# A change to a kernel

A Trainium2 kernel in raw Bass. Each change is traced through the code before it is run; then its result is given, and at the end why.

## The inputs

From the reference program:

~~~python
D_MODEL = 2048
BATCH = 1
SEQ = 256
DEPTH = 2
D_MIX = D_MODEL
D_POOL = D_MIX // 2
POOL_WINDOWS = (2, 4, 8, 16)
N_POOL_GROUPS = len(POOL_WINDOWS)
POOL_C = D_POOL // N_POOL_GROUPS
N_HEADS = 8
NOPE_DIM = 128
ROPE_DIM = 64
V_DIM = 128
D_ATT = N_HEADS * V_DIM
Q_LORA = D_MODEL // 4
KV_LORA = D_MODEL // 4
ROPE_THETA = 10000.0
Q_BLOCK = 128
D_IN = D_POOL + Q_LORA + KV_LORA + ROPE_DIM
D_FF = 5632
CONV_W = 3
PLE_DIM = 256
EPS = 1e-6
kernel_name = 'hybrid_pool_mla_convffn_ple'
_drawn_inputs = setup_inputs
def setup_inputs(seed: int = 0) -> dict:
    key = jax.random.key(seed)
    ks = jax.random.split(key, 24)
    f32 = jnp.float32
    def nrm(k, shape, fan_in):
        return jax.random.normal(k, shape, f32) * (fan_in ** -0.5)
    def gain(k, shape):
        return 1.0 + 0.02 * jax.random.normal(k, shape, f32)
    return {
        'x': jax.random.normal(ks[0], (BATCH, SEQ, D_MODEL), f32),
        'p': jax.random.normal(ks[1], (DEPTH, BATCH, SEQ, PLE_DIM), f32),
        'positions': jnp.broadcast_to(jnp.arange(SEQ, dtype=jnp.int32), (BATCH, SEQ)),
        'norm_mix_g': gain(ks[2], (DEPTH, D_MODEL)),
        'w_in': nrm(ks[3], (DEPTH, D_MODEL, D_IN), D_MODEL),
        'pool_w': nrm(ks[4], (DEPTH, N_POOL_GROUPS, POOL_C, POOL_C), POOL_C),
        'pool_scale': gain(ks[5], (DEPTH, D_POOL)),
        'q_norm_g': gain(ks[6], (DEPTH, Q_LORA)),
        'w_uq': nrm(ks[7], (DEPTH, Q_LORA, N_HEADS * (NOPE_DIM + ROPE_DIM)), Q_LORA),
        'kv_norm_g': gain(ks[8], (DEPTH, KV_LORA)),
        'w_ukv': nrm(ks[9], (DEPTH, KV_LORA, N_HEADS * (NOPE_DIM + V_DIM)), KV_LORA),
        'w_out': nrm(ks[10], (DEPTH, D_MIX, D_MODEL), D_MIX),
        'norm_ffn_g': gain(ks[11], (DEPTH, D_MODEL)),
        'w_up': nrm(ks[12], (DEPTH, D_MODEL, 2 * D_FF), D_MODEL),
        'conv_w': nrm(ks[13], (DEPTH, CONV_W, D_FF), CONV_W),
        'conv_b': 0.01 * jax.random.normal(ks[14], (DEPTH, D_FF), f32),
        'w_down': nrm(ks[15], (DEPTH, D_FF, D_MODEL), D_FF),
        'norm_ple_g': gain(ks[16], (DEPTH, D_MODEL)),
        'w_ple': nrm(ks[17], (DEPTH, PLE_DIM, D_MODEL), PLE_DIM),
        'w_ple_gate': nrm(ks[18], (DEPTH, D_MODEL, D_MODEL), D_MODEL),
        'final_norm_g': gain(ks[19], (D_MODEL,)),
    }
def setup_inputs(seed=0):
    import zlib
    import numpy as np
    out = dict(_drawn_inputs(seed))
    spreads = {}
    factors = {'norm_mix_g': 3.844,
     'pool_scale': 3.944,
     'q_norm_g': 8.0,
     'kv_norm_g': 8.0,
     'norm_ffn_g': 3.499,
     'conv_b': 8.0,
     'norm_ple_g': 8.0,
     'final_norm_g': 2.917}
    for name, (base, spread) in spreads.items():
        noise = np.random.default_rng([zlib.crc32(name.encode()), seed]).standard_normal(out[name].shape)
        drawn = base * np.exp(spread * noise) if base else spread * noise
        out[name] = __import__('jax').numpy.asarray(drawn.astype(out[name].dtype))
    for name, factor in factors.items():
        out[name] = (out[name] * factor).astype(out[name].dtype)
    return out
~~~

## The kernel

This version passes the check below. Parts that the changes do not touch are left out, as marked.

~~~python
from contextlib import ExitStack
import numpy as np
import concourse.bass as bass
from concourse import mybir
P = 128
F32 = mybir.dt.float32
F32R = mybir.dt.float32r
I32 = mybir.dt.int32
ACT = mybir.ActivationFunctionType
ALU = mybir.AluOpType
POOL_WINDOWS = (2, 4, 8, 16)
HEADS, NOPE, ROPE, VDIM = 8, 128, 64, 128
# ... lines 13 to 17 left out
RAW_SLOTS = 4
# ... lines 19 to 22 left out
BLK = 512
LATE = (6, 6, 4)
T_BANKS = 4
# ... lines 26 to 33 left out
    kt = d_model // P
# ... lines 35 to 85 left out
def build(nc, x, p, positions, norm_mix_g, w_in, pool_w, pool_scale, q_norm_g, w_uq, kv_norm_g, w_ukv,
          w_out, norm_ffn_g, w_up, conv_w, conv_b, w_down, norm_ple_g, w_ple, w_ple_gate, final_norm_g, out):
    L, D, _ = w_in.shape
    S = x.shape[1]
# ... lines 90 to 93 left out
    TT = S // P
    plan = layer_plan(D, D_FF)
    N_BLK, UNITS, KT = plan["n_blk"], plan["units"], plan["kt"]
    CH, BL, JB = plan["chunk"], plan["block"], plan["job"]
    CHUNKS, BLOCKS, JOBS = plan["chunks"], plan["blocks"], plan["jobs"]
# ... lines 99 to 102 left out
    SCALE = float(NOPE + ROPE) ** -0.5
    LW = (LORA + ROPE) // 2
# ... lines 105 to 119 left out
    G_MIX, G_FFN, G_PLE = 0, KT, 2 * KT
    POOL_S = 3 * KT
# ... lines 122 to 127 left out
    ROWS_G = 3 * KT + PKT
    with ExitStack() as ctx:
        def sb(name, shape, dt=F32, scope=ctx):
            return scope.enter_context(nc.sbuf_tensor(name, shape, dt))
        def sem(name):
            return ctx.enter_context(nc.semaphore(name))
        sumsq = sb("sumsq", [P, TT, N_BLK])
        sumsq_lat = sb("sumsq_lat", [P, 2, TT])
        rstds = sb("rstds", [P, 6, TT])
        rstd = {n: rstds[:, i, :] for i, n in enumerate(("mix", "q", "kv", "ffn", "ple", "final"))}
        band_lo = sb("band_lo", [P, len(POOL_WINDOWS), 16], F32R)
# ... lines 139 to 145 stand in the diff
        ident = sb("ident", [P, P])
        mask = sb("mask", [P, 2 * P])
        band_hi = sb("band_hi", [P, len(POOL_WINDOWS), 3 * P], F32R)
        k_hi = sb("k_hi", [P, S], F32R)
# ... lines 150 to 152 left out
        prm_all = sb("prm_all", [P, L + 1, N_PRM])
        prm = prm_all[:, L, :]
        part = sb("part", [P, TT, 2])
        mean = sb("mean", [P, TT])
# ... lines 157 to 159 left out
        mx, nmx, psums, prec = (soft[:, i] for i in range(4))
        with ExitStack() as scope:
            rows_g = sb("rows_g", [ROWS_G, L, P], scope=scope)
            rows_c = [sb(f"rows_c{i}", [2 * FKT, L, P], scope=scope) for i in range(2)]
# ... lines 164 to 173 left out
        with ExitStack() as scope:
            with ExitStack() as early:
                lat = sb("lat", [P, 2, TT, BLK], scope=early)
                kr_tok = sb("kr_tok", [P, TT, P], scope=early)
                kr_in = sb("kr_in", [P, TT, ROPE], scope=early)
                kr_tmp = sb("kr_tmp", [P, 2, TT, ROPE // 2], scope=early)
                sq_lat = sb("sq_lat", [P, TT, BLK], scope=early)
            with ExitStack() as early:
                qr_tok = sb("qr_tok", [P, TT, BLK], scope=early)
                qr_tmp = sb("qr_tmp", [P, 2, BLK // 2], scope=early)
# ... lines 184 to 186 left out
            with ExitStack() as early:
                up_ = (sb("upool_hi", [P, TT, BLK], F32R, scope=early),
                       sb("upool_lo", [P, TT, BLK], F32R, scope=early))
            prob = sb("prob", [P, 2, 3 * P], scope=scope)
            pt = (sb("pt_hi", [P, 3 * P], F32R, scope=scope), sb("pt_lo", [P, 3 * P], F32R, scope=scope))
        with ExitStack() as scope:
# ... lines 193 to 197 left out
            gt = (sb("gt_hi", [P, 4, S], F32R, scope=scope), sb("gt_lo", [P, 4, S], F32R, scope=scope))
            p_tok = sb("p_tok", [P, TT, PLE], scope=scope)
            ppt = (sb("ppt_hi", [P, 2, S], F32R, scope=scope), sb("ppt_lo", [P, 2, S], F32R, scope=scope))
            sq_h = sb("sq_h", [P, TT, BLK], mybir.dt.bfloat16, scope=scope)
# ... lines 202 to 209 stand in the diff
        first_landed = sem("first_landed")
        slot_seen = sem("slot_seen")
        scores_seen = sem("scores_seen")
        hi_done = sem("hi_done")
        lo_done = sem("lo_done")
        w_used = sem("w_used")
        pair_ready = sem("pair_ready")
        acc_free = [sem(f"acc_free{i}") for i in range(2)]
# ... lines 218 to 226 left out
        fin_landed = sem("fin_landed")
        stored = sem("stored")
# ... lines 229 to 233 left out
        h_ready = sem("h_ready")
        sq_done = sem("sq_done")
# ... lines 236 to 269 left out
        g_lo = sem("g_lo")
        p_hi = sem("p_hi")
        ple_step = sem("ple_step")
        fin_done = sem("fin_done")
# ... lines 274 to 286 stand in the diff
            return m % HALF_SLOTS
        def span(m):
            i = m // 2 - CH["ckr"]
            n = LATE[i % len(LATE)] // 2 * LW if 0 <= i < 2 * len(LATE) else HALF
            return (m % 2) * n, n
        def block_ready(eng, l, b, v=None):
            base = l * (2 * CHUNKS) if v is None else l * (2 * CHUNKS) + v * UNIT_HALVES
            eng.wait_ge(w_used, base + (HALF_SLOTS + LAST[b] + 1))
        def halves_used(eng, l, m, v=None):
            base = l * (2 * CHUNKS) if v is None else l * (2 * CHUNKS) + v * UNIT_HALVES
            eng.wait_ge(w_used, base + (HALF_SLOTS + m + 1))
        def scalar_of(col):
            return prm[:, col:col + 1]
        def load_x(eng, j):
            cols = slice(j * BLK, (j + 1) * BLK)
            eng.dma_start(h[:, :, cols], x.rearrange("o (t p) n -> p (o t) n", p=P)[:, :, cols]).then_inc(
# ... lines 303 to 305 left out
        def _(sp):
            def load(l, c, pieces):
                slot = c % RAW_SLOTS
                sp.wait_ge(lo_done, 2 * CHUNKS * l + 2 * c + 2)
                sp.sem_inc(slot_seen, 1)
                src, width, shape = pieces
                dst = raw[:, slot, 0:width]
                if shape is not None:
                    dst = dst.rearrange("p (a b) -> p a b", b=shape)
                sp.dma_start(dst, src).then_inc(raw_landed[slot], 16)
            def load_first(l):
                sp.wait_ge(lo_done, 2 * CHUNKS * l + 2)
                sp.sem_inc(slot_seen, 1)
# ... lines 319 to 330 left out
            for l in range(L):
# ... lines 332 to 367 left out
                def load_at(l, c, before, pieces):
                    slot = c % RAW_SLOTS
                    sp.wait_ge(lo_done, 2 * CHUNKS * l + 2 * before + 2 * c + 2)
                    sp.sem_inc(slot_seen, 1)
                    src, width, shape = pieces
                    sp.dma_start(raw[:, slot, 0:width].rearrange("p (a b) -> p a b", b=shape),
                                 src).then_inc(raw_landed[slot], 16)
                c = gate_up(l, 0, c)
                with sp.Fori(1, UNITS) as u:
                    before = (u - 1) * UNIT_CHUNKS
                    n = c
                    for col in (0, D_FF):
                        for k in range(KT // 4):
# ... lines 381 to 389 left out
                for i in range(2):
                    load(l, c, (rows(w_ple, l, 0, 2, i * 2 * BLK, 2 * BLK), CHUNK, 2 * BLK))
                    c += 1
                    for j in (2 * i, 2 * i + 1):
                        for k in range(KT // 4):
                            load(l, c, square(w_ple_gate, l, k, j * BLK))
# ... lines 396 to 406 stand in the diff
            def step(ins):
                n[0] += 1
                ins.then_inc(pool_setup, 1)
# ... lines 410 to 413 left out
            for i, value in enumerate((1.0 / D, 1.0 / LORA, EPS, -0.5, 0.5)):
# ... lines 415 to 448 left out
            for c0, g in ((G_Q, q_norm_g), (G_KV, kv_norm_g)):
                pool.dma_start(prm_all[:, 0:L, c0:c0 + LKT], g.rearrange("l (p k) -> p l k", k=LKT)).then_inc(
# ... lines 451 to 462 left out
            def factor(done, src, dst, n_terms, step0, halved=False):
                k = 0
                pool.wait_ge(rstd_done, done + 1)
                if src.shape[-1] == N_BLK and len(src.shape) == 3:
                    pool.tensor_tensor(part[:, :, :], src[:, :, 0:2], src[:, :, 2:4], ALU.add).then_inc(rstd_step, 1)
                    pool.wait_ge(rstd_step, step0 + 1)
                    pool.tensor_tensor(mean[:, :], part[:, :, 0], part[:, :, 1], ALU.add).then_inc(rstd_step, 1)
                    pool.wait_ge(rstd_step, step0 + 2)
                    k, src = 2, mean[:, :]
                pool.tensor_tensor(mean[:, :], src, consts[:, n_terms, :], ALU.mult).then_inc(rstd_step, 1)
                pool.wait_ge(rstd_step, step0 + k + 1)
                pool.tensor_tensor(mean[:, :], mean[:, :], consts[:, C_EPS, :], ALU.add).then_inc(rstd_step, 1)
                pool.wait_ge(rstd_step, step0 + k + 2)
                ins = pool.tensor_tensor(dst[:, :], mean[:, :], consts[:, C_POWER, :], ALU.pow)
                if halved:
                    ins.then_inc(rstd_step, 1)
                    pool.wait_ge(rstd_step, step0 + k + 3)
                    ins = pool.tensor_tensor(dst[:, :], dst[:, :], consts[:, C_HALF, :], ALU.mult)
# ... lines 481 to 483 left out
            for l in range(L):
                pool.wait_ge(sq_done, TT * (3 * N_BLK * l + SQ + 2))
                factor(5 * l + 0, sumsq[:, :, :], rstd["mix"], C_D, STEPS * l)
                pool.wait_ge(sq_lat_done, 2 * TT * l + TT)
                factor(5 * l + 1, sumsq_lat[:, 0, :], rstd["q"], C_LORA, STEPS * l + 4)
# ... lines 489 to 491 left out
                factor(5 * l + 2, sumsq_lat[:, 1, :], rstd["kv"], C_LORA, STEPS * l + 6)
                pool.wait_ge(sq_done, TT * (3 * N_BLK * l + SQ + N_BLK + 2))
                factor(5 * l + 3, sumsq[:, :, :], rstd["ffn"], C_D, STEPS * l + 8)
                block_ready(pool, l, BL["ffn"])
                pool.dma_start(p_tok[:, :, :], p_v[bass.ds(l, 1)].rearrange("l p t n -> p (l t) n")).then_inc(
                    p_landed, 16)
                pool.wait_ge(g_hi, UNITS * l + UNITS)
                pool.tensor_tensor(xa[1][:, 0:4, :], conv[:, :, :], xa[0][:, 0:4, :].bitcast(F32),
# ... lines 500 to 514 stand in the diff
            for dst, a, b, op in ((part[:, :, 0], sumsq[:, :, 0], sumsq[:, :, 1], ALU.add),
                                  (part[:, :, 1], part[:, :, 0], sumsq[:, :, 2], ALU.add),
                                  (part[:, :, 0], part[:, :, 1], consts[:, C_D, :], ALU.mult),
                                  (part[:, :, 1], part[:, :, 0], consts[:, C_EPS, :], ALU.add)):
                pool.tensor_tensor(dst, a, b, op).then_inc(rstd_step, 1)
                k += 1
                pool.wait_ge(rstd_step, k)
            for t in range(TT):
                pool.wait_ge(fin_step, t + 1)
                pool.tensor_tensor(rstd["final"][:, t:t + 1], mean[:, t:t + 1], consts[:, C_POWER, t:t + 1],
                                   ALU.pow).then_inc(rstd_done, 1)
        @block.scalar
        def _(act):
            copy = nc.scalar.activation
            act.dma_start(rows_g[0:KT], norm_mix_g.rearrange("l (k p) -> k l p", p=P)).then_inc(mix_landed, 16)
            load_x(act, 0)
            for i, g in ((1, norm_ffn_g), (2, norm_ple_g)):
                act.dma_start(rows_g[KT * i:KT * (i + 1)], g.rearrange("l (k p) -> k l p", p=P)).then_inc(
# ... lines 533 to 535 left out
            def split(l, m):
                c = m // 2
                if m % (2 * CHUNKS) == 0:
                    act.wait_ge(first_landed, l * 16 + (m // (2 * CHUNKS) * 16 + 16))
                else:
                    act.wait_ge(raw_landed[c % RAW_SLOTS],
                                l * (CHUNKS // RAW_SLOTS * 16) + (c // RAW_SLOTS * 16 + 16))
                act.wait_ge(w_used, l * (2 * CHUNKS) + m + 1)
                at, n = span(m)
                copy(w_hi[:, half_of(m), 0:n], raw[:, c % RAW_SLOTS, at:at + n], ACT.Copy).then_inc(hi_done, 1)
            def steps(l, a, b):
                for m in range(a, b):
                    if l * (2 * CHUNKS) + m + AHEAD < L * (2 * CHUNKS):
                        split(l, m + AHEAD)
            act.sem_inc(sq_done, TT)
            def gained(l, job, dst, kt, gain, done):
                act.wait_ge(t_ready, turned(l, job))
                for i in range(2):
                    ins = copy(dst[0][:, kt + i, :], tps[:, job % T_BANKS, i * S:(i + 1) * S], ACT.Copy,
                               scale=scalar_of(gain + i))
# ... lines 556 to 564 left out
            def angles():
                act.wait_ge(dve_setup, DVE_REDUCED)
                copy(sin[:, :, :], red[:, 0], ACT.Sin).then_inc(act_setup, 1)
                copy(cos[:, :, :], red[:, 1], ACT.Sin).then_inc(act_setup, 1)
                copy(table_word[:, :], inv_freq[:, 0:1], ACT.Tanh)
            def squares(l, j, number):
                if number != 0:
                    act.wait_ge(h_ready, 3 * N_BLK * l + N_BLK + number)
                for t in range(TT):
                    if number == 0 and t == 0:
                        act.wait_ge(h_part, l + 1)
                    elif number == 0:
                        act.wait_ge(h_ready, 3 * N_BLK * l + N_BLK)
                    act.wait_ge(sq_done, TT * (3 * N_BLK * l + SQ + number) + t + 1)
                    copy(sq_h[:, t, :], h[:, t, j * BLK:(j + 1) * BLK], ACT.Square,
                         accum_out=sumsq[:, t, j:j + 1]).then_inc(sq_done, 1)
            def last_tanh(l, t):
                b = BL["ple"] + 2 * N_BLK - 1
                if t == 0:
                    act.wait_ge(first_rows, l + 1)
                    act.wait_ge(h_ready, 3 * N_BLK * l + N_BLK + 2 * N_BLK + N_BLK - 2)
                else:
                    block_ready(act, l, b)
                copy(sg[:, 1, t, :], acc[b % 2][:, t, :], ACT.Tanh, scale=rstd["ple"][:, t:t + 1]).then_inc(
                    acc_free[b % 2], 1)
            def whole(l, b, bank, dst, done):
                copy(dst, acc[b % 2][:, bank, :], ACT.Copy).then_inc(done, 1)
            for l in range(L):
# ... lines 593 to 615 left out
                def latent(i):
                    b = BL["cq"] + 2 * i
                    block_ready(act, l, b)
                    if i == 0:
                        act.wait_ge(rstd_done, 5 * l + 2)
                        for t in range(TT):
                            copy(lat[:, i, t, :], acc[b % 2][:, t, :], ACT.Copy,
                                 scale=rstd["mix"][:, t:t + 1]).then_inc(acc_free[b % 2], 1)
                    else:
                        for t in range(TT):
                            copy(kr_in[:, t, :], acc[b % 2][:, t, KVR:LW], ACT.Copy,
                                 scale=rstd["mix"][:, t:t + 1]).then_inc(kr_out, 1)
                        for t in range(TT):
                            copy(lat[:, i, t, LW:LORA], acc[b % 2][:, t, 0:KVR], ACT.Copy,
                                 scale=rstd["mix"][:, t:t + 1]).then_inc(acc_free[b % 2], 1)
                    for t in range(TT):
# ... lines 632 to 634 left out
                        copy(sq_lat[:, t, :], lat[:, i, t, :], ACT.Square,
                             accum_out=sumsq_lat[:, i, t:t + 1]).then_inc(sq_lat_done, 1)
# ... lines 637 to 645 left out
                for t in range(TT):
                    copy(lat[:, 1, t, 0:LW], acc[b % 2][:, t, 0:LW], ACT.Copy,
                         scale=rstd["mix"][:, t:t + 1]).then_inc(acc_free[b % 2], 1)
# ... lines 649 to 659 left out
                def pooled(i):
                    b = BL["pool"] + i
                    block_ready(act, l, b)
                    for t in range(TT):
                        copy(up_[0][:, t, :], acc[b % 2][:, t, :], ACT.Copy,
                             scale=rstd["mix"][:, t:t + 1]).then_inc(upool_hi, 1)
# ... lines 666 to 710 left out
                def pool_rows(n):
                    b = BL["poolw"] + n
                    block_ready(act, l, b)
                    for k in range(4):
                        kt = 4 * n + k
                        copy(xb[0][:, kt, :], acc[b % 2][:, k // 2, (k % 2) * S:(k % 2 + 1) * S], ACT.Copy,
                             scale=scalar_of(POOL_S + kt)).then_inc(ypool_hi, 1)
                for i in range(HEADS + 2):
# ... lines 719 to 728 left out
                    if i < HEADS:
                        act.wait_ge(s_ready, HEADS * l + i + 1)
                        copy(prob[:, i % 2, 0:P], prob[:, i % 2, 0:P], ACT.Exp, bias=nmx[:, i % 2, 0:1],
                             scale=SCALE, accum_out=psums[:, i % 2, 0:1])
                        copy(prob[:, i % 2, P:3 * P], prob[:, i % 2, P:3 * P], ACT.Exp, bias=nmx[:, i % 2, 1:2],
                             scale=SCALE, accum_out=psums[:, i % 2, 1:2]).then_inc(e_done, 1)
# ... lines 735 to 764 left out
                def unit(l, u, v, with_down):
# ... lines 766 to 781 left out
                    copy(gate_f[:, :, :], conv[:, :, :], ACT.Tanh, scale=0.5).then_inc(tanh_done, 1)
# ... lines 783 to 785 left out
                    copy(up_f[:, :, :], tps[:, :, S:2 * S], ACT.Copy).then_inc(up_lo, 1)
# ... lines 787 to 792 left out
                copy(xa[0][:, 0:4, :], conv[:, :, :], ACT.Copy).then_inc(g_hi, 1)
# ... lines 794 to 799 left out
                copy(ppt[0][:, :, :].rearrange("p a b -> p (a b)"), tps[:, JB["p"] % T_BANKS, :], ACT.Copy).then_inc(
# ... lines 801 to 803 left out
                def pw_out(i):
                    for k in range(2):
# ... lines 806 to 810 left out
                        for t in range(TT):
                            copy(pw[:, i, t, k * BLK:(k + 1) * BLK], acc[b % 2][:, t, :], ACT.Copy).then_inc(
                                acc_free[b % 2], 1)
                def gate_tanh(j):
# ... lines 815 to 819 left out
                    if j >= 2:
                        act.wait_ge(h_ready, 3 * N_BLK * l + N_BLK + 2 * N_BLK + j - 1)
                    for t in range(TT):
                        if j == N_BLK - 1:
                            last_tanh(l, t)
                        else:
                            copy(sg[:, j % 2, t, :], acc[b % 2][:, t, :], ACT.Tanh,
                                 scale=rstd["ple"][:, t:t + 1]).then_inc(acc_free[b % 2], 1)
# ... lines 828 to 847 left out
                if l < L - 1:
                    act.wait_ge(prm_ready, l + 3)
                    for i in range(4):
                        mix_job(l + 1, i)
                steps(l, e0 + 34, e0 + 36)
                squares(l + 1, 2, 3 - N_BLK)
# ... lines 854 to 879 stand in the diff
            def step(ins):
                n[0] += 1
                ins.then_inc(dve_setup, 1)
            def after():
                dve.wait_ge(dve_setup, n[0])
            dve.sem_inc(h_ready, N_BLK)
            dve.sem_inc(h_part, 1)
            dve.sem_inc(lo_done, 2 * RAW_SLOTS)
            dve.sem_inc(acc_free[0], 2)
# ... lines 889 to 894 left out
            dve.tensor_copy(prm[:, 0:KT], acc[1][:, 0, 0:KT]).then_inc(prm_ready, 1)
            dve.wait_ge(prm_ready, 1)
            def split(l, m, v=None):
                c = m // 2
                if v is None:
                    base = l * (2 * CHUNKS)
                else:
                    base = l * (2 * CHUNKS) + v * UNIT_HALVES
                dve.wait_ge(hi_done, base + (m + 1))
                dve.wait_ge(w_used, base + (m + 1))
                at, n = span(m)
                dve.tensor_tensor(w_lo[:, half_of(m), 0:n], raw[:, c % RAW_SLOTS, at:at + n],
                                  w_hi[:, half_of(m), 0:n].bitcast(F32), ALU.subtract).then_inc(lo_done, 1)
# ... lines 908 to 911 left out
            def lo(dst, src, hi, gain=None):
# ... lines 913 to 915 left out
            def gained(l, job, dst, kt, gain, hi_sem, value):
# ... lines 917 to 928 left out
            def angles():
# ... lines 930 to 945 left out
                parts = [6.28125]
# ... lines 947 to 966 left out
            for l in range(L):
# ... lines 968 to 1136 left out
                def add_block(l, b, j, v, finished):
                    block_ready(dve, l, b, v)
                    for t in range(TT):
                        hb = h[:, t, j * BLK:(j + 1) * BLK]
# ... lines 1141 to 1163 left out
                def unit(l, u, vv, with_down):
# ... lines 1165 to 1204 left out
                    dve.tensor_tensor(gate_f[:, :, :], *by_row(gate_f[:, :, :]), ALU.mult).then_inc(gate_step, 1)
                    go(10, 11)
                    dve.wait_ge(gate_step, 3 * UNITS * l + 3 * u + 3)
                    for ft in range(4):
                        dve.tensor_scalar(conv[:, ft, :], gate_f[:, ft, :], tap(2, ft),
                                          prm[:, bass.ds(4 * u + (BIAS + ft), 1)], ALU.mult,
                                          ALU.add).then_inc(conv_step, 1)
                    go(11, 12)
                    for ft in range(4):
                        dve.wait_ge(conv_step, c0 + (ft + 1))
                        dve.scalar_tensor_tensor(conv[:, ft, 1:S], gate_f[:, ft, 0:S - 1], tap(1, ft), conv[:, ft, 1:S],
                                                 ALU.mult, ALU.add).then_inc(conv_step, 1)
# ... lines 1217 to 1224 left out
                    dve.scalar_tensor_tensor(conv[:, :, :], gate_f[:, :, :], 1.0, conv[:, :, :], ALU.add,
                                             ALU.mult).then_inc(silu_done, 1)
                    go(15, 16)
                    dve.wait_ge(silu_done, 2 * UNITS * l + 2 * u + 1)
                    dve.tensor_tensor(conv[:, :, :], *by_row(conv[:, :, :]), ALU.mult).then_inc(silu_done, 1)
                    def gated():
                        dve.wait_ge(up_lo, UNITS * l + u + 1)
                        dve.tensor_tensor(up_f[:, :, :], tps[:, :, 0:S], up_f[:, :, :], ALU.add).then_inc(up_done, 1)
# ... lines 1233 to 1235 left out
                        dve.scalar_tensor_tensor(conv[:, :, :], up_f[:, :, :], 0.5, conv[:, :, :], ALU.mult,
                                                 ALU.mult).then_inc(g_done, 1)
                    def add_down(j):
# ... lines 1239 to 1242 left out
                        for t in range(TT):
                            hb = h[:, t, j * BLK:(j + 1) * BLK]
                            dve.tensor_tensor(hb, tps[:, 2 * (j - 2) + t, :], hb, ALU.add).then_inc(t_done, 1)
# ... lines 1246 to 1261 left out
                d0 = 2 * (CHUNKS - 4 * N_BLK - 2 - N_BLK)
                e0 = d0 + 2 * N_BLK
                bd = BL["ple"] - N_BLK
                def ple_job(j):
                    for i in (2 * j, 2 * j + 1):
                        gained(l, JB["ple_norm"] + i, xb, 2 * i, G_PLE + 2 * i, hT_hi, 3 * HJ * l + 2 * HJ + i + 1)
# ... lines 1268 to 1270 left out
                lo(two(ppt[1]), tps[:, JB["p"] % T_BANKS, :], two(ppt[0])).then_inc(t_done, P_JOBS)
                steps(l, d0 + 1, d0 + 2)
                for j in range(N_BLK):
                    add_block(l, bd + j, j, None, True)
# ... lines 1275 to 1292 stand in the diff
                        dve.wait_ge(acc_free[b % 2], BLOCKS * l + 2 * (b // 2 + 2))
                    if j % 2 == 0:
                        bp = BL["ple"] + 4 * (j // 2) + 1
                        dve.wait_ge(acc_free[bp % 2], BLOCKS * l + 2 * (bp // 2 + 2))
                    pj = slice((j % 2) * BLK, (j % 2 + 1) * BLK)
                    def opened(t):
                        sgt = sg[:, j % 2, t, :]
                        dve.scalar_tensor_tensor(sgt, sgt, 1.0, pw[:, j // 2, t, pj], ALU.add,
                                                 ALU.mult).then_inc(ple_step, 1)
                    def added(t):
                        hb = h[:, t, j * BLK:(j + 1) * BLK]
                        dve.wait_ge(ple_step, TT * N_BLK * l + TT * j + t + 1)
                        return dve.scalar_tensor_tensor(hb, sg[:, j % 2, t, :], 0.5, hb, ALU.mult, ALU.add)
                    if j < N_BLK - 1:
                        for t in range(TT):
# ... lines 1308 to 1323 stand in the diff
                steps(l, e0 + 12, e0 + 20)
                gate(1)
                steps(l, e0 + 20, e0 + 30)
                gate(2)
                steps(l, e0 + 30, e0 + 34)
                if l < L - 1:
                    dve.tensor_copy(prm, prm_all[:, l + 1, :]).then_inc(prm_ready, 1)
                    dve.wait_ge(prm_ready, l + 3)
                    for i in range(4):
# ... lines 1333 to 1340 stand in the diff
            pe.wait_ge(pool_setup, 9)
            for _ in range(WARM):
                pe.transpose(tps[:, T_BANKS - 1, 0:P], ident[:, :], ident[:, :])
            pe.wait_ge(mix_landed, 16)
            pe.transpose(acc[1][:, 0, 0:KT], rows_g[0:KT, 0, :], ident[0:KT, 0:KT]).then_inc(prm_t, 1)
            def three(dst, a_hi, a_lo, b_hi, b_lo, first, last):
                pe.matmul(dst, a_hi, b_hi, start=first, stop=False)
                pe.matmul(dst, a_lo, b_hi, start=False, stop=False)
                return pe.matmul(dst, a_hi, b_lo, start=False, stop=last)
            def halves(l, m, v=None):
                base = l * (2 * CHUNKS) + (2 * RAW_SLOTS + m + 1) if v is None else \
                    l * (2 * CHUNKS) + v * UNIT_HALVES + (2 * RAW_SLOTS + m + 1)
                pe.wait_ge(lo_done, base)
                return w_hi[:, half_of(m), :], w_lo[:, half_of(m), :]
            def free_acc(l, b, v=None):
                if v is None:
                    pe.wait_ge(acc_free[b % 2], BLOCKS * l + 2 * (b // 2 + 1))
                else:
                    pe.wait_ge(acc_free[b % 2], BLOCKS * l + ACC_UNIT * v + 2 * (b // 2 + 1))
            def square_half(l, m, b, x, kt, first, last, v=None):
                hi, lo = halves(l, m, v)
                if first:
                    free_acc(l, b, v)
                for k in range(2):
                    cols = slice(k * BLK, (k + 1) * BLK)
                    for t in range(TT):
                        tok = slice(t * P, (t + 1) * P)
                        ins = three(acc[b % 2][:, t, :], x[0][:, kt + k, tok], x[1][:, kt + k, tok], hi[:, cols],
                                    lo[:, cols], first and k == 0, last and k == 1)
                ins.then_inc(w_used, 1)
            def square_halves(l, m, b, x, a, z, v=None):
                for i in range(a, z):
                    square_half(l, m + i, b, x, 2 * i, i == 0, i == KT // 2 - 1, v)
# ... lines 1374 to 1378 left out
            def block_split(l, b, v=None):
                if v is None:
                    pe.wait_ge(acc_free[b % 2], BLOCKS * l + 2 * (b // 2 + 2))
                else:
                    pe.wait_ge(acc_free[b % 2], BLOCKS * l + ACC_UNIT * v + 2 * (b // 2 + 2))
# ... lines 1384 to 1403 left out
            for l in range(L):
# ... lines 1405 to 1424 left out
                def late_half(i, blk):
                    hi, lo = halves(l, 2 * CH["ckr"] + 6 * blk + i)
# ... lines 1427 to 1431 left out
                    for k in range(kt, kt + nk):
                        cols = slice((k - kt) * LW, (k - kt + 1) * LW)
                        for t in range(TT):
                            tok = slice(t * P, (t + 1) * P)
# ... lines 1436 to 1621 left out
                def down(m, b, g, v=None, job=None):
                    for i in range(2):
                        hi, lo = halves(l, m + i, v)
                        if i == 0 and job is None:
                            free_acc(l, b, v)
                        for k in range(2):
                            cols = slice(k * BLK, (k + 1) * BLK)
                            for t in range(TT):
                                tok = slice(t * P, (t + 1) * P)
                                ft = 2 * i + k
                                if job is None:
                                    dst = acc[b % 2][:, t, :]
                                elif ft == 0:
                                    dst = new_job(l, job + t, v)
                                else:
                                    dst = tps[:, (job + t) % T_BANKS]
# ... lines 1638 to 1641 left out
                def by_rows(m, bank, a, z, v, cautious=False):
                    for i in range(a, z):
                        hi, lo = halves(l, m + i, v)
                        def wide(ns):
                            for k in range(2):
                                for n in ns:
                                    kt = 2 * i + k
                                    dst = bank(n, kt == 0)
# ... lines 1650 to 1670 left out
                        ins.then_inc(w_used, 1)
                def unit(u, v, with_down):
# ... lines 1673 to 1683 left out
                    else:
                        by_rows(m0, gate_bank, 0, 2, v, True)
                        pe.wait_ge(h_ready, 3 * N_BLK * l + N_BLK + 4)
# ... lines 1687 to 1707 left out
                m, b = 2 * (CH["ple"] - N_BLK), BL["ple"] - N_BLK
                pe.wait_ge(g_lo, UNITS * l + UNITS)
                for j in range(N_BLK):
                    for i in down(m + 2 * j, b + j, xa):
                        if i == 0 and j == 0:
                            pe.wait_ge(p_landed, 16 * l + 16)
                            turn(l, JB["p"], lambda t, n: p_tok[:, t, n * P:(n + 1) * P])
                        elif i == 0:
# ... lines 1716 to 1725 stand in the diff
                                kt = 2 * i + k
                                ins = three(acc[b % 2][:, t, :], xb[0][:, kt, tok], xb[1][:, kt, tok], hi[:, cols],
                                            lo[:, cols], False, kt == KT - 1)
                            if t == TT - 1:
                                ins.then_inc(w_used, 1)
                        if t == 0:
                            ins.then_inc(first_rows, 1)
                m, b = 2 * CH["ple"], BL["ple"]
                jobs_split(l, JB["p"])
                for i in range(2):
                    parts = [halves(l, m), None]
                    for n in range(2):
                        free_acc(l, b + n)
                        cols = slice(n * BLK, (n + 1) * BLK)
                        for k in range(2):
                            if n == 0 and k == 1:
                                parts[1] = halves(l, m + 1)
                            hi, lo = parts[k]
                            for t in range(TT):
                                tok = slice(t * P, (t + 1) * P)
                                ins = three(acc[(b + n) % 2][:, t, :], ppt[0][:, k, tok], ppt[1][:, k, tok],
                                            hi[:, cols], lo[:, cols], k == 0, k == 1)
                            if n == 1:
                                ins.then_inc(w_used, 1)
# ... lines 1750 to 1752 left out
                    if i == 0:
                        pe.wait_ge(h_ready, 3 * N_BLK * l + N_BLK + 2 * N_BLK)
                        turn_h(l, JB["ple_norm"], 6)
                        turn_h(l, JB["ple_norm"], 7)
# ... lines 1757 to 1768 stand in the diff
                                jobs_split(l, JB["ple_norm"] + 7)
                            square_halves(l, m, b, xb, 6, 8)
                        m, b = m + 8, b + 1
_INS = ['x', 'p', 'positions', 'norm_mix_g', 'w_in', 'pool_w', 'pool_scale', 'q_norm_g', 'w_uq', 'kv_norm_g',
# ... lines 1773 to 1787 left out
~~~

## The check

Each version is built for the chip and then run in the instruction-level simulator with its race detector on. The run must end, and the outputs must be finite and agree with the reference within bounds. A version can fail by a data race, a semaphore race, a deadlock, NaN or inf, wrong values, a read of memory that it has not written, or a refusal by the build. The simulator fills memory that was never written with NaN and refuses most reads of bytes that still belong to an earlier tile.

## Change 1, to the kernel above

~~~diff
--- before.py
+++ after.py
@@ -139,7 +139,11 @@
         raw = sb("raw", [P, RAW_SLOTS, CHUNK])
         w_hi = sb("w_hi", [P, HALF_SLOTS, HALF], F32R)
         w_lo = sb("w_lo", [P, HALF_SLOTS, HALF], F32R)
-        x_both = sb("xa", [P, KT, 2, S], F32R)
+        with ExitStack() as early:
+            x_both = sb("xa", [P, KT, 2, S], F32R, scope=early)
+        h_g = sb("h_g", [P, TT, D])
+        fin_g = sb("fin_g", [P, D])
+        sb("below_xb", [P, D])
         xa = (x_both[:, :, 0, :], x_both[:, :, 1, :])
         xb = (sb("xb_hi", [P, KT, S], F32R), sb("xb_lo", [P, KT, S], F32R))
         h = sb("h", [P, TT, D])
@@ -202,8 +206,6 @@
         with ExitStack() as scope:
             pw = sb("pw", [P, 2, TT, 2 * BLK], scope=scope)
             sg = sb("sg", [P, 2, TT, BLK], scope=scope)
-        with ExitStack() as scope:
-            fin_g = sb("fin_g", [P, D], scope=scope)
         acc = [ctx.enter_context(nc.psum_tensor(f"acc{i}", [P, 2, BLK], F32)) for i in range(2)]
         tps = ctx.enter_context(nc.psum_tensor("tps", [P, T_BANKS, BLK], F32))
         raw_landed = [sem(f"raw_landed{i}") for i in range(RAW_SLOTS)]
@@ -274,13 +276,13 @@
         fin_gained = sem("fin_gained")
         fin_wide = sem("fin_wide")
         fin_step = sem("fin_step")
+        fin_last = sem("fin_last")
         first_rows = sem("first_rows")
         h_part = sem("h_part")
         LAT_Q, LAT_KV = 0, LKT
         DIFF = 2 * LKT
         Q_T, K_T = 0, HEADS
         HJ = KT // 2
-        h_g = raw[:, RAW_SLOTS - 1, :].rearrange("p (t n) -> p t n", t=TT)
         SQ = N_BLK - 1
         STEPS = 4 + 2 + 2 + 4 + 5
         def half_of(m):
@@ -396,11 +398,14 @@
                             c += 1
                 assert c == CHUNKS
             o_v = out.rearrange("o (t p) n -> p (o t) n", p=P)
-            for t in range(TT):
-                for j in range(2, N_BLK):
-                    sp.wait_ge(fin_done, (N_BLK - 2) * t + j - 1)
-                    sp.dma_start(o_v[:, t, j * BLK:(j + 1) * BLK], h[:, t, j * BLK:(j + 1) * BLK]).then_inc(stored, 16)
-            sp.wait_ge(stored, 16 * 3 * TT)
+            sp.wait_ge(fin_done, 1)
+            sp.dma_start(o_v[:, 0, 2 * BLK:D], h_g[:, 0, 2 * BLK:D]).then_inc(stored, 16)
+            sp.wait_ge(fin_wide, 1)
+            sp.dma_start(o_v[:, 0, 0:2 * BLK], h_g[:, 0, 0:2 * BLK]).then_inc(stored, 16)
+            for j in range(2, N_BLK):
+                sp.wait_ge(fin_done, j)
+                sp.dma_start(o_v[:, 1, j * BLK:(j + 1) * BLK], h_g[:, 1, j * BLK:(j + 1) * BLK]).then_inc(stored, 16)
+            sp.wait_ge(stored, 16 * 5)
         @block.gpsimd
         def _(pool):
             n = [0]
@@ -500,15 +505,16 @@
                                    ALU.subtract).then_inc(g_lo, 1)
                 pool.wait_ge(sq_done, TT * (3 * N_BLK * l + SQ + 2 * N_BLK + 2))
                 factor(5 * l + 4, sumsq[:, :, :], rstd["ple"], C_D, STEPS * l + 12, halved=True)
-            pool.wait_ge(h_ready, 3 * N_BLK * L + 2)
+            pool.wait_ge(h_ready, 3 * N_BLK * L)
             pool.dma_start(fin_g[:, :], final_norm_g.rearrange("(o n) -> o n", o=1).broadcast_to([P, D])).then_inc(
                 fin_landed, 16)
             pool.wait_ge(fin_landed, 16)
-            pool.wait_ge(h_ready, 3 * N_BLK * L + 3)
-            pool.wait_ge(lo_done, 2 * CHUNKS * L + 2 * RAW_SLOTS)
-            for t in range(TT):
-                pool.tensor_tensor(h_g[:, t, :], h[:, t, 0:2 * BLK], fin_g[:, 0:2 * BLK], ALU.mult).then_inc(
-                    fin_gained, 1)
+            for j in range(N_BLK - 1):
+                pool.wait_ge(h_ready, 3 * N_BLK * L + 1 + j)
+                cols = slice(j * BLK, (j + 1) * BLK)
+                pool.tensor_tensor(h_g[:, :, cols], h[:, :, cols],
+                                   fin_g[:, cols].unsqueeze(1).broadcast_to([P, TT, BLK]), ALU.mult).then_inc(
+                                       fin_gained, 1)
             pool.wait_ge(rstd_done, 5 * L + 1)
             pool.wait_ge(sq_done, TT * (3 * N_BLK * L + SQ + 1))
             k = STEPS * L
@@ -854,26 +860,25 @@
                 if l < L - 1:
                     gate_tanh(3)
             def last_square(t):
-                if t == 0:
-                    act.wait_ge(h_part, L + 1)
-                else:
-                    act.wait_ge(h_ready, 3 * N_BLK * L + N_BLK)
                 act.wait_ge(sq_done, TT * (3 * N_BLK * L + SQ) + t + 1)
                 copy(sq_h[:, t, :], h[:, t, SQ * BLK:D], ACT.Square, accum_out=sumsq[:, t, SQ:SQ + 1]).then_inc(
                     sq_done, 1)
             def scale_rows(t):
                 act.wait_ge(rstd_done, 5 * L + 2 + t)
-                act.wait_ge(fin_gained, t + 1)
-                copy(h_g[:, t, :], h_g[:, t, :], ACT.Copy, scale=rstd["final"][:, t:t + 1]).then_inc(fin_wide, 1)
-                act.wait_ge(fin_wide, t + 1)
-                act.dma_start(out.rearrange("o (t p) n -> p (o t) n", p=P)[:, t, 0:2 * BLK], h_g[:, t, :]).then_inc(
-                    stored, 16)
+                act.wait_ge(fin_gained, 2)
+                copy(h_g[:, t, 0:2 * BLK], h_g[:, t, 0:2 * BLK], ACT.Copy, scale=rstd["final"][:, t:t + 1]).then_inc(
+                    fin_wide, 1)
             last_tanh(L - 1, 0)
+            act.wait_ge(h_part, L + 1)
             last_square(0)
+            scale_rows(0)
             last_tanh(L - 1, 1)
-            scale_rows(0)
+            act.wait_ge(h_ready, 3 * N_BLK * L + N_BLK)
             last_square(1)
             scale_rows(1)
+            act.wait_ge(fin_wide, TT)
+            act.dma_start(out.rearrange("o (t p) n -> p (o t) n", p=P)[:, 1, 0:2 * BLK], h_g[:, 1, 0:2 * BLK]).then_inc(
+                stored, 16)
         @block.vector
         def _(dve):
             n = [0]
@@ -1275,18 +1280,20 @@
                     steps(l, d0 + 2 + 2 * j, d0 + 3 + 2 * j)
                     ple_job(j)
                     steps(l, d0 + 3 + 2 * j, d0 + 4 + 2 * j)
-                def final_rows(t):
+                def last_gain(t, cols):
+                    dve.wait_ge(fin_landed, 16)
+                    dve.tensor_tensor(h_g[:, t, cols], h[:, t, cols], fin_g[:, cols], ALU.mult).then_inc(fin_last, 1)
+                def mean_of(t):
                     dve.wait_ge(sq_done, TT * (3 * N_BLK * L + SQ + 1) + t + 1)
                     dve.wait_ge(rstd_step, STEPS * L + 4)
-                    one = slice(t, t + 1)
-                    dve.scalar_tensor_tensor(mean[:, one], sumsq[:, one, SQ], 1.0 / D, part[:, one, 1], ALU.mult,
-                                             ALU.add).then_inc(fin_step, 1)
-                    dve.wait_ge(fin_landed, 16)
+                    dve.scalar_tensor_tensor(mean[:, t:t + 1], sumsq[:, t, SQ:SQ + 1], 1.0 / D, part[:, t:t + 1, 1],
+                                             ALU.mult, ALU.add).then_inc(fin_step, 1)
+                def scaled(t, cols):
                     dve.wait_ge(rstd_done, 5 * L + 2 + t)
-                    for j in range(2, N_BLK):
-                        hb = h[:, t, j * BLK:(j + 1) * BLK]
-                        dve.scalar_tensor_tensor(hb, hb, rstd["final"][:, one], fin_g[:, j * BLK:(j + 1) * BLK],
-                                                 ALU.mult, ALU.mult).then_inc(fin_done, 1)
+                    dve.wait_ge(fin_gained, N_BLK - 1)
+                    dve.wait_ge(fin_last, t + 1)
+                    dve.tensor_scalar(h_g[:, t, cols], h_g[:, t, cols], rstd["final"][:, t:t + 1], None,
+                                      ALU.mult).then_inc(fin_done, 1)
                 def gate(j):
                     b = BL["ple"] + 2 + j + 2 * (j // 2)
                     if j < N_BLK - 1:
@@ -1308,16 +1315,24 @@
                             opened(t)
                         for t in range(TT):
                             ins = added(t)
-                    else:
+                    elif l < L - 1:
                         for t in range(TT):
                             dve.wait_ge(acc_free[b % 2], BLOCKS * l + (2 * (b // 2 + 1) + t + 1))
                             opened(t)
                             ins = added(t)
                             if t < TT - 1:
                                 ins.then_inc(h_part, 1)
-                                if l == L - 1:
-                                    dve.wait_ge(h_part, L + 1)
-                                    final_rows(t)
+                    else:
+                        dve.wait_ge(acc_free[b % 2], BLOCKS * l + (2 * (b // 2 + 1) + 1))
+                        opened(0)
+                        added(0).then_inc(h_part, 1)
+                        dve.wait_ge(h_part, L + 1)
+                        last_gain(0, slice(3 * BLK, D))
+                        mean_of(0)
+                        scaled(0, slice(2 * BLK, D))
+                        dve.wait_ge(acc_free[b % 2], BLOCKS * l + (2 * (b // 2 + 1) + 2))
+                        opened(1)
+                        ins = added(1)
                     ins.then_inc(h_ready, 1)
                 steps(l, e0 + 2, e0 + 12)
                 gate(0)
@@ -1333,8 +1348,12 @@
                         mix_job(l + 1, i)
                 steps(l, e0 + 34, e0 + 36)
                 gate(3)
-            dve.wait_ge(h_ready, 3 * N_BLK * L + N_BLK)
-            final_rows(TT - 1)
+                if l == L - 1:
+                    dve.wait_ge(h_ready, 3 * N_BLK * L + N_BLK)
+                    last_gain(1, slice(3 * BLK, D))
+                    mean_of(1)
+                    for j in range(2, N_BLK):
+                        scaled(1, slice(j * BLK, (j + 1) * BLK))
         @block.tensor
         def _(pe):
             pe.sem_inc(w_used, HALF_SLOTS)
@@ -1716,10 +1735,10 @@
                             pe.wait_ge(h_ready, 3 * N_BLK * l + N_BLK + N_BLK + j)
                             turn_h(l, JB["ple_norm"], 2 * j - 2)
                             turn_h(l, JB["ple_norm"], 2 * j - 1)
-                def last_rows(m, b):
+                def last_rows(m, b, i0):
                     for t in range(TT):
                         tok = slice(t * P, (t + 1) * P)
-                        for i in range(5, KT // 2):
+                        for i in range(i0, KT // 2):
                             hi, lo = halves(l, m + i)
                             for k in range(2):
                                 cols = slice(k * BLK, (k + 1) * BLK)
@@ -1757,12 +1776,13 @@
                         jobs_split(l, JB["ple_norm"] + 5)
                     for j in range(2):
                         if i == 1 and j == 1:
-                            square_halves(l, m, b, xb, 0, 5)
+                            i0 = 5 if l < L - 1 else 4
+                            square_halves(l, m, b, xb, 0, i0)
                             if l < L - 1:
                                 pe.wait_ge(h_ready, 3 * N_BLK * (l + 1) + 2)
                                 for k in range(4):
                                     turn_h(l + 1, JB["mix"], k)
-                            last_rows(m, b)
+                            last_rows(m, b, i0)
                         else:
                             square_halves(l, m, b, xb, 0, 6)
                             if i == 0 and j == 0:
~~~

### Trace

1. The hunks, in diff order.
 - `x_both` goes into a closed `early` scope. `h_g` [P,2,2048], `fin_g` [P,2048] and `below_xb` [P,2048] are allocated next.
 - The later `fin_g` scope goes, the `h_g` view of `raw` slot 3 goes, and `fin_last` is added.
 - SP's stores become four DMAs out of `h_g`, with a final `stored` wait of 16*5.
 - Pool gains columns 0 to 1535 in three products, and its waits change.
 - ACT's tail is reordered: `scale_rows(0)` now precedes the second `last_tanh`.
 - DVE: `final_rows` becomes `last_gain`, `mean_of` and `scaled`, and the last gate of the last layer gets its own branch.
 - PE: `last_rows` takes `i0`, which is 4 in the last layer.

2. Space. D=2048, KT=16, S=256, TT=2. `x_both` is 16*2*256*4 = 32768 bytes per partition. `h_g` is 2*2048*4 = 16384, `fin_g` 8192, `below_xb` 8192, in total 32768. The three cover exactly the bytes of xa, so xb starts where it did. Nothing grows, and `fin_g` leaves another scope.

3. Is xa still in use when the new names are written? The last printed xa use is `down(m + 2 * j, b + j, xa)` in the four blocks before PLE. Its tile is written by ACT (`g_hi`) and pool (`g_lo`). PLE matmuls use `ppt` and `xb`. The next writer would be `mix_job(l + 1, i)`, which is under `if l < L - 1`.
 The earliest new write is the `fin_g` DMA after `pool.wait_ge(h_ready, 3 * N_BLK * L)`. With N_BLK=4, `h_ready` starts at 4 and gains 12 a layer; `gate_tanh` for j=2 waits 12l+4+8+1 = 12L+1 in the last layer, meaning gate(0) done. So 12L means all four `add_block` results of the down product are in. Each waits `block_ready(dve, ...)` on `w_used`, incremented by PE's matmuls. The chain PE read, `w_used`, DVE add, `h_ready`, pool closes reuse for the DMA. `h_g` writes follow at 12L+1 or later, and DVE's and ACT's come after semaphores from pool. Ordered.

4. Does pool read h before it is final? Loop j=0,1,2 waits 12L+1, 12L+2, 12L+3, which are gates 0, 1 and 2. Each gate writes only its own columns and increments after the write. Gate 3 writes columns 1536 to 2047 while pool may read 1024 to 1535: disjoint. DVE no longer scales h in place, so no later write meets these reads. The removed `lo_done` wait guarded `raw`, which `h_g` no longer aliases.
 Shapes: `fin_g[:, cols].unsqueeze(1).broadcast_to([P, TT, BLK])` matches [128,2,512]; all operands are SBUF, which GpSimd may access.

5. Who writes all of `h_g` before reads? Pool writes 0 to 1535 for both t. `last_gain(t, slice(3 * BLK, D))` writes 1536 to 2047. ACT reads 0 to 1023 after `fin_gained` 2, that is j=0 and j=1. `scaled` reads 1024 to 2047 after `fin_gained` 3 and `fin_last` t+1. `fin_last` orders DVE's read after DVE's own write, which the Trainium skill's Vector engine page says the queue alone does not do. All columns are written and awaited.

6. Is the last gate in a cycle? ACT: `last_tanh(L-1,0)` needs `first_rows` = L and `h_ready` 12L+2. DVE then opens row 0, increments `h_part` to L+1 and issues `last_gain(0)`, needing `fin_landed` only. ACT's `last_square(0)` needs `h_part` L+1. Before it `sq_done` is TT*(12L+4); after it one more, the value in `mean_of(0)`. Pool's four steps need TT*(12L+SQ+1) = TT*(12L+4), reached without row 0. They raise `rstd_step` to STEPS*L+4. `mean_of(0)` raises `fin_step` to 1, pool writes the final factor, and `rstd_done` is 5L+2. Then `scale_rows(0)` and `scaled(0)` go. Neither needs ACT's second tanh.
 Next ACT runs `last_tanh(L-1,1)`, which needs PE's `w_used`; DVE waits `acc_free` for it, opens row 1, and `h_ready` reaches 12L+4. ACT waits that, squares row 1; DVE waits it, gains, takes mean, and scales at `rstd_done` 5L+3. No edge points backwards.

7. Is a wait lost from the ACT reorder? `last_square` lost its `h_part` and `h_ready` waits, but both stand before the calls. `scale_rows` lost the `fin_wide` wait before its DMA; `act.wait_ge(fin_wide, TT)` stands before the row 1 DMA, and SP waits `fin_wide` 1 before row 0. Completion is awaited in both.

8. Store counts. `fin_done`: `scaled(0)` gives 1, `scaled(1)` gives 2 (j=2) and 3 (j=3). SP waits 1, then j=2 and j=3 with exactly these meanings. Stores: row 0 upper, row 0 lower, row 1 two blocks, and ACT's row 1 lower. Five times 16 is the final wait, and the columns tile both rows. The one new semaphore, `fin_last`, has one incrementing engine, and `stored` is awaited only at its full total.

9. PE with `i0` = 4. Halves 0 to 3 run for both t; halves 4 to 7 run whole for t=0, then t=1, and release `w_used` only at t=1. So row 0 needs half m+7 split with only m+3 released, which needs HALF_SLOTS of at least 4. The old 5 needed 3. HALF_SLOTS stands in left-out lines. ACT and DVE finish these splits before `last_tanh` and gate(3): `steps` up to e0+36 = 2*CHUNKS precedes both, and they wait only on `w_used`. At any depth of 4 or more nothing stalls; `LATE` groups of six halves and four raw chunks of two halves each suggest more, without settling it. Accumulation is unaffected: `start` is False from kt=8, `stop` at kt=15. Row 0 and row 1 sit in separate banks, so ACT's read of `acc[b % 2][:, 0]` does not collide with row 1's matmuls.

10. Small operands. `mean_of` takes [P,1] slices throughout, and `part[:, t:t + 1, 1]` was ordered by `rstd_step`. `tensor_scalar` with a [P,1] factor and None as second scalar is a one-operation SBUF form. Pool reads `mean[:, 0]` and DVE writes `mean[:, 1]`, disjoint.

11. Weighing. No printed line gives a fault. The riskiest new access is the `fin_g` DMA and `h_g` over xa's bytes; `pool.wait_ge(h_ready, 3 * N_BLK * L)` closes it. The residual risk is the unseen HALF_SLOTS for the four held halves. The forecast is that the version passes.

Verdict before the run: it passes the check (chance of passing: 84 in 100).

### Result

The version passed the check.

## Why change 1 passed

A near version failed with a data race:

~~~text
PsumBankConflict: PSUM bank conflict (core 0): Activation READ(acc1) and the earlier PE WRITE(acc1) both use PSUM bank 3, partitions 0-31, and nothing orders them: the earlier instruction is PE instruction #11646 and engine Activation is only synchronized with PE instructions through #11639.
Prior Instruction I-11413 :  PE Matmult wait:S[lo_done]>=774 out=[dt.float32@acc1_set+768:[[1024, 128], [1, 256]]] in=[dt.float32r@w_hi_set+3328:[[6144, 128], [1, 256]], dt.float32r@xb_hi_set+2688:[[4096, 128], [1, 128]]] start_tensor_calc=False stop_tensor_calc=False tile_size=(128, 128) tile_position=(0, 0) 
[cut]
~~~

From that version to this one (the hunks that bear on the fault; 5 others are left out):

~~~diff
--- before.py
+++ after.py
@@ -862,10 +860,8 @@
                 if l < L - 1:
                     gate_tanh(3)
-            def last_square(number, t, cols, total):
-                act.wait_ge(sq_done, TT * (3 * N_BLK * L + SQ) + number + 1)
-                copy(sq_h[:, t, cols], h[:, t, SQ * BLK:D][:, cols], ACT.Square, accum_out=total).then_inc(sq_done, 1)
-            def last_half_tanh(cols):
-                b = BL["ple"] + 2 * N_BLK - 1
-                return copy(sg[:, 1, 1, cols], acc[b % 2][:, 1, cols], ACT.Tanh, scale=rstd["ple"][:, 1:2])
+            def last_square(t):
+                act.wait_ge(sq_done, TT * (3 * N_BLK * L + SQ) + t + 1)
+                copy(sq_h[:, t, :], h[:, t, SQ * BLK:D], ACT.Square, accum_out=sumsq[:, t, SQ:SQ + 1]).then_inc(
+                    sq_done, 1)
             def scale_rows(t):
                 act.wait_ge(rstd_done, 5 * L + 2 + t)
@@ -873,17 +869,11 @@
                 copy(h_g[:, t, 0:2 * BLK], h_g[:, t, 0:2 * BLK], ACT.Copy, scale=rstd["final"][:, t:t + 1]).then_inc(
                     fin_wide, 1)
-            left, right = slice(0, S), slice(S, BLK)
             last_tanh(L - 1, 0)
             act.wait_ge(h_part, L + 1)
-            last_square(0, 0, slice(0, BLK), sumsq[:, 0, SQ:SQ + 1])
-            act.wait_ge(first_cols, 1)
-            last_half_tanh(left).then_inc(tanh_cols, 1)
+            last_square(0)
             scale_rows(0)
-            block_ready(act, L - 1, BL["ple"] + 2 * N_BLK - 1)
-            last_half_tanh(right).then_inc(tanh_cols, 1)
-            act.wait_ge(h_part, L + 2)
-            last_square(1, 1, left, sumsq[:, 1, SQ:SQ + 1])
+            last_tanh(L - 1, 1)
             act.wait_ge(h_ready, 3 * N_BLK * L + N_BLK)
-            last_square(2, 1, right, mx[:, 0, 0:1])
+            last_square(1)
             scale_rows(1)
             act.wait_ge(fin_wide, TT)
@@ -1760,18 +1739,13 @@
                     for t in range(TT):
                         tok = slice(t * P, (t + 1) * P)
-                        parts = 2 if l == L - 1 and t == TT - 1 else 1
-                        nw = BLK // parts
-                        for c in range(parts):
-                            for i in range(i0, KT // 2):
-                                hi, lo = halves(l, m + i)
-                                for k in range(2):
-                                    cols = slice(k * BLK + c * nw, k * BLK + (c + 1) * nw)
-                                    kt = 2 * i + k
-                                    ins = three(acc[b % 2][:, t, c * nw:(c + 1) * nw], xb[0][:, kt, tok],
-                                                xb[1][:, kt, tok], hi[:, cols], lo[:, cols], False, kt == KT - 1 and c == parts - 1)
-                                if t == TT - 1 and c == parts - 1:
-                                    ins.then_inc(w_used, 1)
-                            if parts == 2 and c == 0:
-                                ins.then_inc(first_cols, 1)
+                        for i in range(i0, KT // 2):
+                            hi, lo = halves(l, m + i)
+                            for k in range(2):
+                                cols = slice(k * BLK, (k + 1) * BLK)
+                                kt = 2 * i + k
+                                ins = three(acc[b % 2][:, t, :], xb[0][:, kt, tok], xb[1][:, kt, tok], hi[:, cols],
+                                            lo[:, cols], False, kt == KT - 1)
+                            if t == TT - 1:
+                                ins.then_inc(w_used, 1)
                         if t == 0:
                             ins.then_inc(first_rows, 1)
~~~

The place most easily broken is ACT reading `acc[b % 2]` while PE still runs `last_rows`. For row 0, `ins.then_inc(first_rows, 1)` fires when the last of row 0's matmuls completes. PE's later writes go to row 1, which is another bank, since each `acc[b % 2][:, t, :]` is 512 fp32 = 2 KiB. For row 1, `last_tanh` takes `block_ready(act, l, b)`. This waits on `w_used`, which PE raises in `last_rows` only at `if t == TT - 1:`, after both column slices of a half (the `LAST` table is not printed).

The near version split row 1 into two 256-column passes in one bank and let ACT pass on `act.wait_ge(first_cols, 1)`. The message shows PE writing at `acc1_set+768`, that is 512 + 256: row 1, right half. ACT's read is likely `last_half_tanh(left)`, because the right half stood behind `block_ready`. The columns are disjoint, but the message reports bank 3, partitions 0-31, unordered.

The deciding rule, in the message and on the Trainium skill's PSUM page, goes by bank and 32-partition quadrant, disjoint columns included. On the chip: not run for this kernel.

The trace in hindsight. The forecast was right. Step 9 decided it with "Row 0 and row 1 sit in separate banks", joined to step 6's point that the second tanh "needs PE's `w_used`". Step 11 ranked the reuse of xa's bytes as riskiest; the near run shows that the bank was at least as exposed.

Step 9 is false in "they wait only on `w_used`": ACT's `split` also waits `first_landed` or `raw_landed`, and DVE's also waits `hi_done`.

Step 9 left HALF_SLOTS open (at least 4 needed); the pass settles that no stall occurs. Step 3 rested on left-out lines for `mix_job` as the next writer of xa and for the `w_used` increments in `down`; the pass found no race there.

To carry over. When a change lets ACT read part of a matmul result early, check which PSUM bank PE writes next: another bank is safe, while other columns of the same bank and partitions need a wait, by ACT or by PE, that orders the read and PE's writes there.
